# A change to a kernel

A Trainium2 kernel in raw Bass. Each change is traced through the code before it is run; then its result is given, and at the end why.

## The inputs

From the reference program:

~~~python
D_MODEL = 1024
BATCH = 1
SEQ = 128
DEPTH = 2
DEC_BATCH = 1
DEC_SEQ = 256
PAST_LEN = 128
GRID_W = 64
N_AB = (DEPTH + 1) // 2
N_C = DEPTH // 2
EPS = 1e-6
RW_HEADS = 8
RW_HEAD = 64
RW_DIM = RW_HEADS * RW_HEAD
W_LORA = 64
A_LORA = 64
G_LORA = 128
LNX_EPS = 64e-5
RW_IN = 3 * RW_DIM + W_LORA + A_LORA + G_LORA
RW_SPLITS = (RW_DIM, 2 * RW_DIM, 3 * RW_DIM, 3 * RW_DIM + W_LORA, 3 * RW_DIM + W_LORA + A_LORA)
MLA_HEADS = 4
QK_NOPE = 128
QK_ROPE = 64
QK_HEAD = QK_NOPE + QK_ROPE
V_HEAD = 128
Q_LORA = 256
KV_LORA = 128
MLA_DIM = MLA_HEADS * V_HEAD
MLA_IN = Q_LORA + KV_LORA + QK_ROPE
AB_IN = RW_IN + MLA_IN
ROPE_THETA = 10000.0
Q_BLOCK = 128
HY_SHORT = 3
HY_BANDS = 16
HY_EMB = 1 + 2 * HY_BANDS
HY_HIDDEN = 64
HY_TARGET = 1e-2
HY_FAST = 0.3
HY_SLOW = 1.5
PEER_KEYS = 128
PEER_N = PEER_KEYS * PEER_KEYS
PEER_HEADS = 8
PEER_DKEY = 256
PEER_TOPK = 16
TOKEN_BLOCK = 128
kernel_name = 'rwkv7_mla_hyena_peer_prefix_diffusion_step'
~~~

The reference program's inputs, by name, type and shape:

~~~text
x_prompt: float32 [1, 128, 1024]
x_sample: float32 [1, 256, 1024]
state_rwkv_fwd: float32 [1, 1, 8, 64, 64]
state_rwkv_bwd: float32 [1, 1, 8, 64, 64]
cache_mla_ckv: float32 [1, 1, 128, 128]
cache_mla_kpe: float32 [1, 1, 128, 64]
c: float32 [1, 1024]
c_ctx: float32 [1024]
norm_g: float32 [2, 2, 1024]
w_mod: float32 [2, 1024, 6144]
b_mod: float32 [2, 6144]
ab_w_in: float32 [1, 1024, 2240]
rw_mu: float32 [1, 1792]
rw_w0: float32 [1, 2, 512]
rw_w2: float32 [1, 2, 64, 512]
rw_a0: float32 [1, 2, 512]
rw_a2: float32 [1, 2, 64, 512]
rw_g2: float32 [1, 128, 512]
rw_k_k: float32 [1, 512]
rw_k_a: float32 [1, 512]
rw_r_k: float32 [1, 8, 64]
rw_lnx_g: float32 [1, 512]
rw_lnx_b: float32 [1, 512]
mla_q_norm: float32 [1, 256]
mla_q_up: float32 [1, 256, 768]
mla_kv_norm: float32 [1, 128]
mla_kv_up: float32 [1, 128, 1024]
mla_qn: float32 [1, 192]
mla_kn: float32 [1, 192]
ab_w_out: float32 [1, 1024, 1024]
hy_w_in: float32 [1, 1024, 3072]
hy_b_in: float32 [1, 3072]
hy_conv_w: float32 [1, 3, 3072]
hy_conv_b: float32 [1, 3072]
hy_f_w1: float32 [1, 33, 64]
hy_f_b1: float32 [1, 64]
hy_f_w2: float32 [1, 64, 64]
hy_f_b2: float32 [1, 64]
hy_f_w3: float32 [1, 64, 2048]
hy_f_freq: float32 [1, 64]
hy_bias: float32 [1, 1024]
hy_w_out: float32 [1, 1024, 1024]
peer_w_q: float32 [2, 1024, 2048]
peer_keys: float32 [2, 8, 2, 128, 128]
peer_u: float32 [2, 16384, 1024]
peer_v: float32 [2, 16384, 1024]
~~~

## The kernel

This version passes the check below. Parts that the changes do not touch are left out, as marked.

~~~python
from contextlib import ExitStack
from itertools import zip_longest
import numpy as np
import concourse.bass as bass
from concourse import mybir
F32 = mybir.dt.float32
U32 = mybir.dt.uint32
BF16 = mybir.dt.bfloat16
F32R = mybir.dt.float32r
ALU = mybir.AluOpType
ACT = mybir.ActivationFunctionType
AX = mybir.AxisListType
P = 128
D = 1024
KD = D // P
TILES = 3
T = TILES * P
# ... lines 18 to 20 left out
PAIRS = HEADS // 2
CH = 64
NCH = T // CH
MLA_HEADS = 4
QK = 192
KEYTILES = 4
SLOT = 4096
RING = 3
TOPK = 16
SIDES = 16
SLICE = 16
# ... lines 32 to 34 left out
BLOCKS = SLICE // STEPS
BUILD = 8
# ... lines 37 to 43 stand in the diff
JOB = {}
# ... lines 45 to 51 stand in the diff
for _j in range(N_JOBS):
    _uv = [_j - JOB[("uv", _l)] for _l in range(2) if 0 <= _j - JOB[("uv", _l)] < UVJOBS]
    _slot = _uv[0] % UVRING if _uv else _j % RING
    _same = [_i for _i in range(_j) if SLOT_OF[_i] == _slot]
    SLOT_OF.append(_slot)
# ... lines 57 to 66 stand in the diff
          ("norm1b", 6, 1), ("wk1", 28, 1), ("sel1", 1, 3), ("hot1", 6, 1), ("gate1b", (6, 7, 14, 15), 1)]
def plan_banks():
    used, first, groups = [0] * 8, {}, {}
    for stage, gs, n in STAGES:
        first[stage], groups[stage] = list(used), range(gs) if isinstance(gs, int) else gs
        for q in groups[stage]:
            used[q % 8] += n
    return first, groups
FIRST, GROUPS = plan_banks()
def use_of(stage, q, i=0):
    same = [g for g in GROUPS[stage] if g % 8 == q % 8]
    before = FIRST[stage][q % 8] + same.index(q)
# ... lines 79 to 90 left out
for _name, _n in [("mu", 14), ("k_k", 4), ("k_a", 4), ("r_k", 4), ("w0", 8), ("a0", 8), ("g", 32), ("b_mod", 96),
                  ("b_in", 24), ("conv_w", 72), ("conv_b", 24), ("bias", 8), ("f_b1", 1), ("f_b2", 1), ("freq", 1),
                  ("cond", 16)]:
# ... lines 94 to 97 left out
def build(nc, io):
    with ExitStack() as ctx:
        def sb(name, shape, dt=F32):
            return ctx.enter_context(nc.sbuf_tensor(name, shape, dt))
        sems = {}
        def s(name):
            if name not in sems:
                sems[name] = ctx.enter_context(nc.semaphore(name))
            return sems[name]
        ring = sb("ring", [P, RING, SLOT])
        x = sb("x", [P, TILES, D])
        cols = sb("cols", [P, N_COLS])
        modc = sb("modc", [P, 2, 48, 2])
        gsc = sb("gsc", [P, KD, 2])
        condT = sb("condT", [P, KD, 2])
        ident = sb("ident", [P, P])
        stacked = sb("stacked", [P, CH])
        iota = sb("iota", [P, P])
        rep16 = sb("rep16", [P, P * BUILD], BF16)
        ones = sb("ones", [P, P])
        headones = sb("headones", [P, P])
        stat = sb("stat", [P, 64])
        elast = sb("elast", [P, 2, PAIRS, NCH])
        coef = sb("coef", [P, PAIRS, NCH])
        shared = sb("shared", [P, 4480])
        masks = shared[:, 0:2048].rearrange("p (m c) -> p m c", m=16)
        ST = shared[:, 2048:3072].rearrange("p (s d m v) -> p s d m v", s=2, d=2, m=PAIRS)
        s0 = shared[0:64, 3072:4096].rearrange("v (d h k) -> v d h k", d=2, h=HEADS)
        scanmask = shared[:, 4096:4480]
# ... lines 127 to 130 left out
        with nc.sbuf_tensor("arena", [P, 27648], F32) as arena, nc.sbuf_tensor("hT", [P, KD, T], F32) as hT:
            pass
        wd = sb("wd", [P, 2, T, SLICE])
        xs = sb("xs", [P, 2, KD, T], F32R)
        us = sb("us", [P, 2, 2, D], F32R)
        vs = sb("vs", [P, 2, 2, D], F32R)
# ... lines 137 to 140 left out
        psum = ctx.enter_context(nc.psum_tensor("psum", [P, 8, 512], F32))
        def area(off, *shape):
            n = 1
            for d in shape:
                n *= d
            assert off + n <= 27648, (off, shape)
            a = arena[:, off:off + n]
            if len(shape) == 1:
                return a
            names = "abcd"[:len(shape)]
            return a.rearrange("p (%s) -> p %s" % (" ".join(names), " ".join(names)),
                               **{names[k]: shape[k] for k in range(len(shape) - 1)})
        rkv = area(0, 12, T)
# ... lines 154 to 162 left out
        q = area(mla0 + 4160, 3, MLA_HEADS, QK)
        kx = area(mla0 + 6464, KEYTILES, MLA_HEADS, QK)
        vx = area(mla0 + 9536, KEYTILES, MLA_HEADS, P)
        qTn = area(mla0 + 11584, MLA_HEADS, T)
        qTr = area(mla0 + 13120, MLA_HEADS, T)
        kTn = area(mla0 + 14656, MLA_HEADS, 4 * P)
        kTr = area(mla0 + 16704, MLA_HEADS, 4 * P)
# ... lines 170 to 172 left out
        rows = area(mla0 + 18752, N_ROWS)
        rope = area(mla0 + 19520, 2, 2, 32)
        rtmp = area(mla0 + 19648, 4, 2, MLA_HEADS, 32)
        assert mla0 + 19648 + 1024 <= 27648
        tilde = area(5376, 8, PAIRS, T)
        gateT = area(17664, PAIRS, T)
        kk = area(19200, PAIRS, T)
        ld = area(20736, PAIRS, T)
        cum = area(22272, PAIRS, T)
        cumx = area(23808, PAIRS, T)
# ... lines 183 to 185 left out
        assert [SLOT_OF[j] for j in SCRATCH] == [0, 1]
        def transients(base, sa):
            m = [base[:, 2560 + 512 * n:3072 + 512 * n] for n in range(10)]
            return [base[:, 0:2560].rearrange("p (n m c) -> p n m c", n=5, m=PAIRS)] + m + [
                base[:, 7680:7936], base[:, 7936:8192], sa]
# ... lines 191 to 197 stand in the diff
        ysq = area(tr0 + 2048, NCH, PAIRS, CH)
        zexp = area(tr0 + 3584, 2, PAIRS, P)
        vtok = area(tr0 + 4608, NCH, PAIRS, CH)
# ... lines 201 to 230 left out
        lo = area(17024, HEADS, TOPK)
        oh = area(17152, HEADS, TOPK, TOPK)
# ... lines 233 to 238 stand in the diff
        def landed(eng, job):
            eng.wait_ge(s("landed%d" % SLOT_OF[job]), 16 * LANDING[job])
        def bank_free(eng, stage, g, i=0):
            u = use_of(stage, g, i)
            if not (isinstance(u, int) and u == 0):
                eng.wait_ge(s("bank_free%d" % (g % 8)), u)
            return psum[:, g % 8, :]
        def bank_full(eng, stage, g, i=0):
            eng.wait_ge(s("bank_full%d" % (g % 8)), use_of(stage, g, i) + 1)
            return psum[:, g % 8, :]
        def full(ins, g):
            ins.then_inc(s("bank_full%d" % (g % 8)), 1)
        def copied(eng, stage, g, i=0):
            eng.wait_ge(s("bank_free%d" % (g % 8)), use_of(stage, g, i) + 1)
        def free(ins, g):
            ins.then_inc(s("bank_free%d" % (g % 8)), 1)
# ... lines 255 to 265 left out
        def tell(eng, ins, name, value):
            ins.then_inc(s(name), 1)
            eng.wait_ge(s(name), value)
# ... lines 269 to 303 left out
        def _(sp):
            for ap, src in [(x[:, 0, :], io["x_prompt"][0]),
# ... lines 306 to 309 left out
                sp.dma_start(ap, src).then_inc(s("inputs"), 16)
            def job_load(j, k, used):
                if used is not None:
                    sp.wait_ge(s("slot_used"), used)
# ... lines 314 to 325 left out
            for l in range(2):
                first = JOB[("uv", l)]
# ... lines 328 to 333 left out
        def _(pool):
            bank_full(pool, "norm0", 5)
            for ap, src in [(masks, io["masks"]), (rows, io["rows"].to_broadcast([P, N_ROWS])),
# ... lines 337 to 341 left out
                pool.dma_start(ap, src).then_inc(s("mixer_params"), 16)
# ... lines 343 to 361 left out
            pool.wait_ge(s("scan_done"), 1)
# ... lines 363 to 371 left out
        def _(pe):
# ... lines 373 to 381 stand in the diff
                    for k in range(KD):
                        ins = mm(b[0:2, :], condT[:, k, :], w[:, k, :], start=k == 0, stop=k == KD - 1)
                        if k == 0 and job > 0:
                            hand_back(ins)
                    full(ins, n)
                def columns(n):
# ... lines 388 to 395 stand in the diff
                    if n > 0:
                        columns(n - 1)
                columns(3)
            def norm_transposes(stage):
                for t in range(TILES):
                    pe.wait_ge(s("normed"), NORM_NO[stage] * TILES + t + 1)
                    for h in range(2):
                        b = bank_free(pe, stage, 2 * t + h)
                        for k in range(4):
                            ins = nc.tensor.transpose(b[:, k * P:(k + 1) * P],
                                                      (xn, xn2)[t % 2][:, (4 * h + k) * P:(4 * h + k + 1) * P], ident[:])
# ... lines 407 to 423 left out
            def out_product(l):
                for j in range(2):
                    job = JOB[("out", l)] + j
# ... lines 427 to 430 left out
            def gate_rows(stage, l):
                pe.wait_ge(s("gate_cols"), GATE_NO[stage] + 1)
                for c in range(2):
                    for h in range(2):
                        g = GROUPS[stage][2 * c + h]
                        b = bank_free(pe, stage, g)
                        for k in range(4):
                            ins = mm(b[:, k * P:(k + 1) * P], gate_bc[:, 8 * c + 4 * h + k, :], ident[:],
                                     start=True, stop=True)
                            if (c, h, k) == (0, 0, 0) and (stage[-1] == "b" or stage == "gate1"):
                                hand_back(ins)
# ... lines 442 to 449 stand in the diff
            for j in range(4):
                job = JOB[("in", 0)] + j
                landed(pe, job)
                w = slot(job).rearrange("p (k n) -> p k n", k=KD)
                for m in range(4 if j < 3 else 2):
                    feature_product("in0", 4 * j + m, w, slice(m * P, (m + 1) * P), back=j > 0 and m == 0)
            job = JOB[("in", 0)] + 4
            landed(pe, job)
            for t in range(TILES):
                token_product("in0", 14 + t, slot(job).rearrange("p (k n) -> p k n", k=KD), 448, t, back=t == 0)
            small = slot(JOB[("small", 0)])
            q_up = small[:, 0:1536].rearrange("p (k n) -> p k n", k=2)
# ... lines 462 to 502 left out
            for h in range(MLA_HEADS):
# ... lines 504 to 506 left out
                for t in range(TILES):
                    keys = slice(0, P) if t == 0 else slice(P, 4 * P)
# ... lines 509 to 531 left out
            for m in range(PAIRS):
                b = bank_free(pe, "knorm", m)
                full(mm(b[:, 0:T], headones[:], ld[:, m, :], start=True, stop=True), m)
            pe.wait_ge(s("lora_in"), 3)
            for d in range(2):
                for part in range(2):
                    for m in range(PAIRS):
                        g = 8 * d + 4 * part + m
                        b = bank_free(pe, "lora", g)
                        full(mm(b[:, 0:T], w2a2[:, d, m * P:(m + 1) * P], lora_rhs[:, part, :],
                                start=True, stop=True), g)
            for m in range(PAIRS):
                b = bank_free(pe, "lora", 16 + m)
                full(mm(b[:, 0:T], g2[:, m * P:(m + 1) * P], gd, start=True, stop=True), 16 + m)
            pe.wait_ge(s("mixer_params"), 16 * 8)
            for d in range(2):
                for h in range(2):
                    b = bank_free(pe, "state_in", 2 * d + h)
                    for n in range(2):
                        m = 2 * h + n
# ... lines 552 to 567 stand in the diff
                S = ST[:, 0 if stage == "scanp" else 1, d]
                def pairs(g, lhsT, rhs, n=P):
                    b = bank_free(pe, stage, sg(d, g), i)
                    for m in range(PAIRS):
                        ins = mm(b[:, m * n:(m + 1) * n], lhsT(m), rhs(m), start=True, stop=True)
                    full(ins, sg(d, g))
# ... lines 574 to 607 left out
                pe.wait_ge(s("state_ready%d" % d), i + (base + 1))
# ... lines 609 to 634 left out
                for m in range(PAIRS):
                    o = b[:, m * CH:(m + 1) * CH]
                    mm(o, ktok[:, m * P:(m + 1) * P], Vt[:, m * CH:(m + 1) * CH], start=True, stop=False)
                    ins = mm(o, btok[:, m * P:(m + 1) * P], SA[:, m * CH:(m + 1) * CH], start=False, stop=True)
                full(ins, sg(d, 25))
            for d in range(2):
                pe.wait_ge(s("state_ready%d" % d), 1)
            with pe.Fori(0, 2) as i:
                both(scan_item("scanp", i, d, 0) for d in range(2))
            for d in range(2):
                pe.wait_ge(s("state_ready%d" % d), 3)
                b = bank_free(pe, "state_out", d)
                for m in range(PAIRS):
                    ins = nc.tensor.transpose(b[0:64, m * P:(m + 1) * P], ST[:, 0, d, m, :], ident[:])
# ... lines 649 to 660 stand in the diff
            gate_rows("gate0", 0)
            for g in range(NCH, 2 * NCH):
                copied(pe, "yT", g)
            copied(pe, "att", 5, MLA_HEADS - 1)
            out_product(0)
            def peer(l):
# ... lines 667 to 670 left out
                for j in range(4):
                    job = JOB[("wq", l)] + j
                    landed(pe, job)
                    w = slot(job).rearrange("p (k n) -> p k n", k=KD)
                    for m in range(4):
                        feature_product("wk%d" % l, WQ[4 * j + m], w, slice(m * P, (m + 1) * P), back=m == 0)
                        if m == 0 and j > 0:
                            key_products(l, j - 1)
# ... lines 679 to 685 stand in the diff
                        ins = nc.tensor.transpose(b[:, n * P:(n + 1) * P], pick[:, n, :], ident[:])
                        if n == 0 and t == (TILES - 1, 0)[l]:
                            hand_back(ins)
                    full(ins, SELG[l])
# ... lines 690 to 704 left out
            def hot(l):
# ... lines 706 to 715 left out
                def products(out, a, b, start, stop, used=False):
                    for n, (ka, kb) in enumerate(((0, 0), (0, 1), (1, 0))):
                        ins = mm(out, a[ka], b[kb], start=start and n == 0, stop=stop and n == 2,
                                 skip_group_check=True)
                        if used and n == 0:
                            ins.then_inc(s("slot_used"), 1)
# ... lines 722 to 781 left out
            for j in range(6):
                job = JOB[("in", 1)] + j
# ... lines 784 to 860 left out
        def _(dve):
# ... lines 862 to 865 left out
            def rms(ss, n, count, eps=EPS):
                a = stat[:, ss:ss + n]
                V.tensor_scalar(a, a, 1.0 / count, eps, ALU.mult, ALU.add).then_inc(s("to_root"), 1)
# ... lines 869 to 891 left out
            def add_out(stage, gate, order):
                for n in (1, 3):
                    copied(dve, gate, GROUPS[gate][n])
                for g, t, h in order:
# ... lines 896 to 902 left out
                    ins = V.tensor_tensor(xs, xs, tmp, ALU.add)
                    if g == 5:
                        x_new[0] += 1
                        tell(dve, ins, "x_new", x_new[0])
# ... lines 907 to 909 left out
            L(V.memset(ones[:], 1.0))
            dve.wait_ge(s("cond_sig"), 1)
            cond = cols[:, COLS["cond"]:COLS["cond"] + 16].rearrange("p (k c) -> p k c", k=KD)
# ... lines 913 to 919 stand in the diff
            mu = cols[:, COLS["mu"]:COLS["mu"] + 14]
            L(V.tensor_scalar(stat[:, 32:46], mu, 0.5, None, ALU.mult))
            L(V.tensor_scalar(stat[:, 46:60], mu, -1.0, 1.0, ALU.mult, ALU.add))
            for g in range(14):
                dst = rkv[:, g, :] if g < 12 else (wdad, gd)[g - 12]
                pd = pad[:, g % 2, :]
                dve.wait_ge(s("bank_free%d" % (g % 8)), use_of("in0", g) + 1)
                L(V.tensor_tensor(padt[:, 1:386], pd[:, 0:385], pd[:, 2:387], ALU.add))
                L(V.tensor_scalar(padt[:, 1:386], padt[:, 1:386], stat[:, 32 + g:33 + g], None, ALU.mult))
                om = stat[:, 46 + g:47 + g]
                L(V.scalar_tensor_tensor(dst[:, 0:P], pd[:, 1:129], om, padt[:, 1:129], ALU.mult, ALU.add))
# ... lines 931 to 1012 left out
            for d in range(2):
# ... lines 1014 to 1019 left out
                tell(dve, V.tensor_tensor(cumx, cum, ld, ALU.subtract), "cums", d + 1)
                dve.wait_ge(s("decays"), d + 1)
                tr, ta, tb, tk = (tilde[:, 4 * d + n] for n in range(4))
                L(V.tensor_tensor(tr, tr, rkv[:, 0:4, :], ALU.mult))
# ... lines 1024 to 1027 left out
                for m in range(PAIRS):
                    L(V.tensor_scalar(lr[:, m, :], lr[:, m, :], -1.0, col("k_a", m), ALU.add, ALU.mult))
                kd = cum
                L(V.scalar_tensor_tensor(kd, lr, 1.0, rkv[:, 4:8, :], ALU.add, ALU.mult))
                L(V.tensor_tensor(tk, tk, kd, ALU.mult))
                if d == 0:
                    tell(dve, V.tensor_copy(gateT, kd), "dir_done", 1)
# ... lines 1035 to 1041 stand in the diff
                    L(ins)
            tell(dve, ins, "gate_free", 1)
            L(V.memset(ST[:, 0], 0.0))
            for g in range(4):
                d, h = g // 2, g % 2
                b = bank_full(dve, "state_in", g)
                free(V.tensor_copy(ST[:, 1, d, 2 * h:2 * h + 2, :], b[:, 0:2 * CH].rearrange("p (m c) -> p m c", m=2)), g)
                copied(dve, "state_in", g)
# ... lines 1050 to 1064 stand in the diff
                c = chunk
                def expand(n):
                    src = tilde[:, 4 * d + n]
                    L(V.tensor_copy(ex[0:64, n, :, 0:CH], src[0:64, :, bass.ts(c, CH)]))
                    V.tensor_copy(ex[64:P, n, :, CH:P], src[64:P, :, bass.ts(c, CH)]).then_inc(s("expanded%d" % d), 1)
# ... lines 1070 to 1073 left out
                dve.wait_ge(s("state_ready%d" % d), i + (base + 1))
# ... lines 1075 to 1086 left out
                V.tensor_tensor(blocks(TT), blocks(TT), eye, ALU.add).then_inc(s("t_ready%d" % d), 1)
# ... lines 1088 to 1092 left out
                for lev in range(1, 6):
# ... lines 1094 to 1103 left out
                    V.tensor_copy(stat[:, 62:63], ones[:, 0:1]).then_inc(s("t_ready%d" % d), 1)
# ... lines 1105 to 1117 left out
                else:
                    ins = V.tensor_copy(stat[:, 61:62], ones[:, 0:1])
                ins.then_inc(s("state_ready%d" % d), 1)
# ... lines 1121 to 1125 left out
            with dve.Fori(0, 4) as i:
                back = dve.snap(5 - i)
                enter(i * per + (c0 + 2 * per))
# ... lines 1129 to 1134 stand in the diff
            n = NCH * PAIRS
            mean, var = stat[:, 0:n], stat[:, n:2 * n]
            L(V.tensor_reduce(mean, yr, AX.X, ALU.add))
# ... lines 1138 to 1140 left out
            L(V.tensor_reduce(var, ysr, AX.X, ALU.add))
            rms(n, n, CH, LNX_EPS)
            L(V.tensor_tensor(ycr, ycr, bc(var, CH), ALU.mult))
# ... lines 1144 to 1156 stand in the diff
                free(V.tensor_tensor(vtok[:, c], b[:, 0:256].rearrange("p (m v) -> p m v", m=PAIRS), cf, ALU.mult), c)
# ... lines 1158 to 1169 stand in the diff
                norm("norm%db" % l, l, 1)
                for g, t in [(g, t) for g in range(4) for t in range(TILES)]:
# ... lines 1172 to 1239 left out
                def dense(g, tok, par):
                    dve.wait_ge(s("w_ready"), g + 1)
                    V.tensor_reduce(wd[:, par, bass.ds(tok, BUILD), :], psum[:, 7, 0:3 * SLICE * BUILD].rearrange(
                        "p (t m n) -> p t n m", t=BUILD, m=3), AX.X, ALU.add).then_inc(s("w_copied"), 1)
                def step(lin, sl, j, u, par, where):
# ... lines 1245 to 1248 left out
                    if build:
                        first = sl(SLICE * BUILD, SLICE * BUILD)
# ... lines 1251 to 1310 left out
            V.tensor_copy(stat[:, 62:63], ones[:, 0:1]).then_inc(s("slot_used"), 1)
            dve.wait_ge(s("slot_used"), JOB[("in", 1)] + 6)
# ... lines 1313 to 1377 left out
            V.tensor_copy(stat[:, 62:63], ones[:, 0:1]).then_inc(s("y_done"), 1)
        @block.scalar
        def _(act):
# ... lines 1381 to 1383 left out
            def root(ss, n):
                roots[0] += 1
                act.wait_ge(s("to_root"), roots[0])
                A(stat[:, ss:ss + n], stat[:, ss:ss + n], ACT.Sqrt).then_inc(s("rooted"), 1)
            def norm(stage, l, part):
# ... lines 1389 to 1395 left out
                tell(act, ins, "x_squares", no + 1)
                root(0, 3)
                act.wait_ge(s("gsc_ready"), no + 1)
                for t in range(TILES):
                    c = 0 if t == 0 else 1
                    for h in range(2):
                        b = bank_full(act, stage, 2 * t + h)
                        for j in range(4):
                            k = 4 * h + j
# ... lines 1405 to 1420 stand in the diff
                    row(n)
                    if n > 0:
                        columns(n - 1)
                columns(3)
            def gate_rows(stage):
                for c in range(2):
                    for h in range(2):
                        g = GROUPS[stage][2 * c + h]
                        b = bank_full(act, stage, g)
                        free(A(gate_row[:, c, 512 * h:512 * h + 512], b, ACT.Copy), g)
# ... lines 1431 to 1440 stand in the diff
                if g >= 2:
                    act.wait_ge(s("shifted"), g - 1)
                b = bank_full(act, "in0", g)
                L(A(pad[:, g % 2, 1:129], b[:, 0:P], ACT.Copy))
                free(A(pad[:, g % 2, 130:386], b[:, P:T], ACT.Copy), g)
            for t in range(TILES):
                b = bank_full(act, "in0", 14 + t)
                free(A(mla[:, t, :], b[:, 0:448], ACT.Copy), 14 + t)
# ... lines 1449 to 1476 left out
            for h in range(MLA_HEADS):
                if h > 0:
                    bank_full(act, "att", 4, h - 1)
                for t, (o, n) in enumerate(((0, 1), (1, 3), (4, 3))):
# ... lines 1481 to 1487 left out
                    A(stat[:, 60:61], ones[:, 0:1], ACT.Copy).then_inc(s("exps"), 1)
# ... lines 1489 to 1495 left out
            A(lora_rhs[64:P, 1, :], wdad[64:P, :], ACT.Copy).then_inc(s("lora_in"), 1)
# ... lines 1497 to 1500 left out
            for d in range(2):
                if d == 0:
                    act.wait_ge(s("kk_ready"), 1)
                else:
                    act.wait_ge(s("dir_done"), 1)
                for part, (dst, name) in enumerate(((ld, "w0"), (lr, "a0"))):
                    for m in range(PAIRS):
                        g = 8 * d + 4 * part + m
                        b = bank_full(act, "lora", g)
# ... lines 1510 to 1515 left out
                for n, (dst, src, sign) in enumerate((((tr, cum, 1.0), (ta, cumx, 1.0), (tb, cum, -1.0)),
                                                      ((tr, cumx, -1.0), (ta, cum, -1.0), (tb, cumx, 1.0)))[d]):
                    ins = A(dst, src, ACT.Exp, scale=sign)
# ... lines 1519 to 1524 stand in the diff
                free(A(gateT[:, m, :], b[:, 0:T], ACT.Copy), 16 + m)
            def scan_item(stage, i, d, base, chunk):
                ex, NT, NTm, Tm, TT, Pm, KT, RkT, RbT, ktok, btok, Vt, Xt, SA = scan_mem[d]
                for n, src in ((3, tilde[:, 4 * d + 3]), (4, rkv[:, 8:12, :])):
                    L(A(ex[0:64, n, :, 0:CH], src[0:64, :, bass.ts(chunk, CH)], ACT.Copy))
                    A(ex[64:P, n, :, CH:P], src[64:P, :, bass.ts(chunk, CH)], ACT.Copy).then_inc(s("expanded%d" % d), 1)
                yield
                for g, dst in ((1, NT), (5, ktok), (6, btok), (7, Vt)):
                    b = bank_full(act, stage, sg(d, g), i)
                    free(A(dst, b[:, 0:dst.shape[1]], ACT.Copy), sg(d, g))
                g = 8
                for lev in range(1, 6):
                    yield
                    b = bank_full(act, stage, sg(d, g), i)
                    free(A(Pm, b, ACT.Copy), sg(d, g))
# ... lines 1540 to 1544 left out
            for d in range(2):
                act.wait_ge(s("state_ready%d" % d), 1)
# ... lines 1547 to 1551 left out
            for d in range(2):
                b = bank_full(act, "state_out", d)
                free(A(s0[:, d].rearrange("v h k -> v (h k)"), b[0:64, :], ACT.Copy), d)
                copied(act, "state_out", d)
                A(stat[:, 60:61], ones[:, 0:1], ACT.Copy).then_inc(s("state_copied"), 1)
                act.wait_ge(s("state_copied"), d + 1)
            with act.Fori(0, 4) as i:
                back = act.snap(5 - i)
# ... lines 1560 to 1566 stand in the diff
                landed(act, JOB[("keys", l)])
                A(subkeys.rearrange("p a n -> p (a n)"), slot(JOB[("keys", l)])[:, 0:2048],
                  ACT.Copy).then_inc(s("subkeys_in"), 1)
                def scores(g):
                    for t in range(TILES):
                        b = bank_full(act, "wk%d" % l, KEYG[t][g])
                        free(A(sc[:, 4 * g:4 * g + 4, t, :], blocks(b), ACT.Copy), KEYG[t][g])
                for g in range(16):
                    b = bank_full(act, "wk%d" % l, WQ[g])
                    free(A(qT[:, g, :], b[:, 0:T], ACT.Copy), WQ[g])
                    if g > 0 and g % 4 == 0:
                        scores(g // 4 - 1)
# ... lines 1579 to 1585 stand in the diff
                    free(A(sel[:, 0:3, t * P:(t + 1) * P], b[:, 0:384].rearrange("p (n c) -> p n c", n=3), ACT.Copy),
                         SELG[l])
                j0 = JOB[("uv", l)]
                c0 = P * l
                A(xs[:, 0], hT[:], ACT.Copy).then_inc(s("x_hi"), 1)
                def u_part(u):
                    A(us[:, u % 2, 0, :], table(j0, u)[0], ACT.Copy).then_inc(s("u_hi"), 1)
                def step(lin, sl, j, u, par, where):
                    n = lin(STEPS, c0 + u)
                    if where != "end":
                        if u % 2 == 1:
                            job = j0 + (u + 1) // 2
                            act.wait_ge(s("landed%d" % SLOT_OF[job]), lin(16, 16 * LANDING[job]))
# ... lines 1599 to 1601 left out
                    A(vs[:, u % 2, 0, :], table(j0, u)[1], ACT.Copy).then_inc(s("v_hi"), 1)
                    act.wait_ge(s("h_ready"), n + 1)
                    at_least(act, "g_made", n - 1)
                    A(gel[:, u % 2, :], psum[:, 6, 0:T], ACT.Gelu_apprx_tanh).then_inc(s("gelu_done"), 1)
                    act.wait_ge(s("g_made"), n + 1)
                    A(gs[:, u % 2, 0, :], gw[:, u % 2, :], ACT.Copy).then_inc(s("g_hi"), 1)
                landed(act, j0)
                u_part(0)
                def first_dense(g, tok, par):
                    act.wait_ge(s("w_ready"), g + 1)
                    A(wd[:, 0, bass.ds(tok, BUILD), :], psum[:, 6 + par, 0:SLICE * BUILD].rearrange(
                        "p (t n) -> p t n", t=BUILD), ACT.Copy).then_inc(s("w_copied"), 1)
# ... lines 1614 to 1649 left out
def weight_jobs(w):
    n = -(-w.shape[1] // 512)
    out = np.zeros((n, P, KD, 512), np.float32)
    for j in range(n):
        part = w[:, 512 * j:512 * (j + 1)]
        out[j, :, :, :part.shape[1]] = part.reshape(KD, P, -1).transpose(1, 0, 2)
    return out.reshape(n, P, SLOT)
# ... lines 1657 to 1686 left out
    for L, o in ((P, 0), (2 * P, P)):
# ... lines 1688 to 1694 left out
def scan_masks():
    j, t = np.arange(P)[:, None] % CH, np.arange(P)[None, :] % CH
    out = []
    for d in range(2):
        for lev in range(6):
# ... lines 1700 to 1703 left out
            out.append(m)
    out += [j < t, j <= t, j > t, j >= t]
    return np.stack(out, 1).astype(np.float32)
def fill(n):
    return np.zeros((P, n), np.float32)
def kernel(**inputs):
# ... lines 1710 to 1712 left out
    f = np.float32
    zpos, window = hyena_constants()
# ... lines 1715 to 1721 stand in the diff
            small[:, 0:1536] = a["mla_q_up"][0].reshape(2, P, 768).transpose(1, 0, 2).reshape(P, 1536)
            small[:, 1536:2560] = a["mla_kv_up"][0]
# ... lines 1724 to 1730 stand in the diff
            win[:, 0:3072] = window.reshape(P, 3072)
            flt[0:64, 0:2048] = a["hy_f_w3"][0]
# ... lines 1733 to 1742 left out
        keys = fill(SLOT)
# ... lines 1744 to 1800 left out
~~~

## The check

Each version is built for the chip and then run in the instruction-level simulator with its race detector on. The run must end, and the outputs must be finite and agree with the reference within bounds. A version can fail by a data race, a semaphore race, a deadlock, NaN or inf, wrong values, a read of memory that it has not written, or a refusal by the build. The simulator fills memory that was never written with NaN and refuses most reads of bytes that still belong to an earlier tile.

## Change 1, to the kernel above

~~~diff
--- before.py
+++ after.py
@@ -37,7 +37,8 @@
 PER_STEP = T // BUILD // SLICE
 NG = T // BUILD
 UVJOBS = 64
-JOB_COUNTS = [[("mod", 12), ("in", 5), ("small", 1), ("scratch", 2), ("out", 2), ("keys", 1), ("wq", 4), ("mod1", 12),
+JOB_COUNTS = [[("mod", 4), ("in", 5), ("small", 1), ("mod0b", 8), ("scratch", 2), ("out", 2), ("keys", 1), ("wq", 4),
+               ("mod1", 12),
                ("uv", UVJOBS)],
               [("in", 6), ("window", 1), ("filter", 1), ("dft", 1), ("out", 2), ("keys", 1),
                ("wq", 4), ("uv", UVJOBS)]]
@@ -45,7 +46,7 @@
 N_JOBS = 0
 for _l, _jobs in enumerate(JOB_COUNTS):
     for _name, _n in _jobs:
-        JOB[("mod", 1) if _name == "mod1" else (_name, _l)] = N_JOBS
+        JOB[{"mod": "mod0", "mod1": "sel0"}.get(_name, _name), _l] = N_JOBS
         N_JOBS += _n
 SLOT_OF, BEFORE, LANDING = [], [], []
 SCRATCH = [JOB[("scratch", 0)], JOB[("scratch", 0)] + 1]
@@ -57,10 +58,10 @@
     BEFORE.append(_same[-1] if _same else -1)
     LANDING.append(len([_i for _i in _same if _i not in SCRATCH]) + 1)
 SCAN_GROUPS = tuple(sorted(8 * (_g // 4) + 4 * _d + _g % 4 for _d in range(2) for _g in range(26)))
-STAGES = [("mod0", 8, 3), ("norm0", 6, 1), ("in0", 17, 1), ("qkvT", 3, 1), ("up", 14, 1), ("headT", 16, 1),
-          ("att", 6, MLA_HEADS), ("knorm", 4, 1), ("lora", 20, 1), ("state_in", 4, 1), ("coef", 1, 1),
+STAGES = [("mod0", 8, 1), ("norm0", 6, 1), ("in0", 17, 1), ("qkvT", 3, 1), ("up", 14, 1), ("headT", 16, 1),
+          ("att", 6, MLA_HEADS), ("knorm", 4, 1), ("lora", 20, 1), ("state_in", 4, 1), ("mod0b", 8, 2),
           ("scanp", SCAN_GROUPS, 2), ("state_out", 2, 1), ("scans", SCAN_GROUPS, 4),
-          ("yT", 12, 1), ("gate0", 4, 1), ("out0", 6, 1), ("norm0b", 6, 1), ("wk0", 28, 1),
+          ("coef", (6,), 1), ("yT", 12, 1), ("gate0", 4, 1), ("out0", 6, 1), ("norm0b", 6, 1), ("wk0", 28, 1),
           ("sel0", 9, 3), ("hot0", 6, 1), ("gate0b", (6, 7, 14, 15), 1),
           ("norm1", 6, 1), ("in1", 24, 1), ("hid", 2, 1), ("filt", 12, 1), ("norm_f", 4, 1),
           ("filtF", 12, 1), ("zT", 6, 1), ("zF", 12, 1), ("conv", 8, 1), ("gate1", 4, 1), ("out1", 6, 1),
@@ -191,7 +192,7 @@
         scan_mem = [transients(arena[:, tr0:tr0 + 8192], area(tr0 + 8192, 256)), transients(flat, area(4608, 256))]
         y = area(1536, NCH, PAIRS, CH)
         lora_rhs = area(26880, 2, T)
-        bexp = area(26880, 2, P)
+        bexp = hT[:, 0, 0:256].rearrange("p (b n) -> p b n", b=2)
         bonus_w = area(0, PAIRS, T)
         lnx = area(tr0, 2, PAIRS, CH)
         yc = area(tr0 + 512, NCH, PAIRS, CH)
@@ -233,6 +234,8 @@
         pick = area(19200, 3, P)
         subkeys = area(20480, SIDES, P)
         modrow = area(22528, 2, 512)
+        MODROW = {"mod0": modrow, "sel0": modrow,
+                  "mod0b": hT[:].rearrange("p k t -> p (k t)")[:, 0:1024].rearrange("p (b n) -> p b n", b=2)}
         block = ctx.enter_context(nc.Block())
         def slot(job):
             return ring[:, SLOT_OF[job], :]
@@ -373,9 +376,9 @@
             mm = nc.tensor.matmul
             def hand_back(ins, jobs=1):
                 ins.then_inc(s("slot_used"), jobs)
-            def adaln_jobs(l, stage, i):
+            def adaln_jobs(stage, i):
                 def row(n):
-                    job = JOB[("mod", l)] + 4 * i + n
+                    job = JOB[(stage, 0)] + 4 * i + n
                     w = slot(job).rearrange("p (k n) -> p k n", k=KD)
                     landed(pe, job)
                     b = bank_free(pe, stage, n, i)
@@ -388,8 +391,10 @@
                     copied(pe, stage, n, i)
                     b = bank_free(pe, stage, 4 + n, i)
                     for m in range(4):
-                        ins = nc.tensor.transpose(b[:, 2 * m:2 * m + 2], modrow[0:2, n % 2, m * P:(m + 1) * P],
-                                                  ident[0:2, 0:2])
+                        ins = nc.tensor.transpose(b[:, 2 * m:2 * m + 2],
+                                                  MODROW[stage][0:2, n % 2, m * P:(m + 1) * P], ident[0:2, 0:2])
+                        if (stage, i, n, m) == ("mod0b", 1, 3, 0):
+                            hand_back(ins)
                     full(ins, 4 + n)
                 for n in range(4):
                     row(n)
@@ -442,8 +447,7 @@
                         full(ins, g)
             pe.wait_ge(s("inputs"), 16 * 8)
             pe.wait_ge(s("cond_ready"), 1)
-            for i in range(3):
-                adaln_jobs(0, "mod0", i)
+            adaln_jobs("mod0", 0)
             norm_transposes("norm0")
             copied(pe, "norm0", 4)
             copied(pe, "norm0", 5)
@@ -552,16 +556,9 @@
                         ins = nc.tensor.transpose(b[:, n * 64:(n + 1) * 64],
                                                   s0[:, d, 2 * m:2 * m + 2, :].rearrange("v h k -> v (h k)"),
                                                   ident[0:64, 0:64])
-                        if (d, h, n) == (0, 0, 0):
-                            hand_back(ins)
                     full(ins, 2 * d + h)
-            b = bank_free(pe, "coef", 0)
-            for n in range(PAIRS * NCH):
-                pe.wait_ge(s("bonus_exp"), n + 1)
-                ins = mm(b[:, n:n + 1], bexp[:, n % 2, :], ones[:, 0:1], start=True, stop=True)
-                if n < PAIRS * NCH - 1:
-                    ins.then_inc(s("bonus_mm"), 1)
-            full(ins, 0)
+            for i in range(2):
+                adaln_jobs("mod0b", i)
             def scan_item(stage, i, d, base):
                 ex, NT, NTm, Tm, TT, Pm, KT, RkT, RbT, ktok, btok, Vt, Xt, SA = scan_mem[d]
                 r_, a_, b_, k_, v_ = (ex[:, n] for n in range(5))
@@ -649,12 +646,19 @@
                 full(ins, d)
             with pe.Fori(0, 4) as i:
                 both(scan_item("scans", i, d, 2) for d in range(2))
+            b = bank_free(pe, "coef", 6)
+            for n in range(PAIRS * NCH):
+                pe.wait_ge(s("bonus_exp"), n + 1)
+                ins = mm(b[:, n:n + 1], bexp[:, n % 2, :], ones[:, 0:1], start=True, stop=True)
+                if n < PAIRS * NCH - 1:
+                    ins.then_inc(s("bonus_mm"), 1)
+            full(ins, 6)
             for part, name in enumerate(("vexp_ready", "yexp_ready")):
                 for c in range(NCH):
                     pe.wait_ge(s(name), c + 1)
                     b = bank_free(pe, "yT", NCH * part + c)
                     for m in range(PAIRS):
-                        ins = mm(b[:, m * CH:(m + 1) * CH], zexp[:, part, m, :], stacked[:], start=True, stop=True)
+                        ins = mm(b[:, m * CH:(m + 1) * CH], zexp[:, c % 2, m, :], stacked[:], start=True, stop=True)
                         if (part, c, m) == (0, 0, 0):
                             hand_back(ins, len(SCRATCH))
                     full(ins, NCH * part + c)
@@ -679,7 +683,7 @@
                 key_products(l, 3)
                 for t in range(TILES):
                     if l == 0:
-                        adaln_jobs(1, "sel0", t)
+                        adaln_jobs("sel0", t)
                     pe.wait_ge(s("picked%d" % l), t + 1)
                     b = bank_free(pe, "sel%d" % l, SELG[l], t)
                     for n in range(3):
@@ -913,7 +917,7 @@
             tell(dve, V.tensor_tensor(condT[:], condT[:], cond, ALU.mult), "cond_ready", 1)
             L(V.tensor_copy(rep16.rearrange("p (n t) -> p n t", t=BUILD), bc(iota[:], BUILD)))
             for n in range(4, 8):
-                copied(dve, "mod0", n, 2)
+                copied(dve, "mod0", n)
             norm("norm0", 0, 0)
             bank_full(dve, "norm0", 5)
             tell(dve, V.memset(pad, 0.0), "pad_zero", 1)
@@ -1035,7 +1039,6 @@
                 else:
                     L(V.tensor_tensor(gateT, gateT, kd, ALU.add))
             L(V.tensor_tensor(bonus_w, gateT, rkv[:, 0:4, :], ALU.mult))
-            L(V.memset(bexp, 0.0))
             for m in range(PAIRS):
                 ins = V.tensor_scalar(bonus_w[:, m, :], bonus_w[:, m, :], col("r_k", m), None, ALU.mult)
                 if m < PAIRS - 1:
@@ -1050,15 +1053,6 @@
             L(V.memset(y, 0.0))
             for d in range(2):
                 tell(dve, V.memset(scan_mem[d][0], 0.0), "state_ready%d" % d, 1)
-            for n in range(PAIRS * NCH):
-                m, c = n // NCH, n % NCH
-                if n >= 2:
-                    dve.wait_ge(s("bonus_mm"), n - 1)
-                L(V.tensor_copy(bexp[0:64, n % 2, 0:CH], bonus_w[0:64, m, c * CH:(c + 1) * CH]))
-                tell(dve, V.tensor_copy(bexp[64:P, n % 2, CH:P], bonus_w[64:P, m, c * CH:(c + 1) * CH]), "bonus_exp", n + 1)
-            b = bank_full(dve, "coef", 0)
-            free(V.tensor_copy(coef[:].rearrange("p m c -> p (m c)"), b[:, 0:PAIRS * NCH]), 0)
-            copied(dve, "coef", 0)
             def scan_item(stage, i, d, base, chunk, seq):
                 ex, NT, NTm, Tm, TT, Pm, KT, RkT, RbT, ktok, btok, Vt, Xt, SA = scan_mem[d]
                 S = ST[:, seq, d]
@@ -1129,6 +1123,7 @@
                 both(scan_item("scans", i, d, 2, (i + 2, back)[d], 1) for d in range(2))
             enter(c0 + 6 * per)
             bank_full(dve, "scans", sg(1, 25), 3)
+            L(V.memset(bexp, 0.0))
             tell(dve, V.memset(zexp, 0.0), "scan_done", 1)
             yr = y.rearrange("p c m v -> p (c m) v")
             ycr, ysr = (a.rearrange("p c m v -> p (c m) v") for a in (yc, ysq))
@@ -1144,13 +1139,9 @@
             dve.wait_ge(s("lnx_loaded"), 16 * 4)
             for m, op in ((0, ALU.mult), (1, ALU.add)):
                 L(V.tensor_tensor(yc, yc, lnx[:, m].unsqueeze(1).to_broadcast([P, NCH, PAIRS, CH]), op))
-            def expand_z(part, src, c, name):
-                if c > 0:
-                    bank_full(dve, "yT", NCH * part + c - 1)
-                L(V.tensor_copy(zexp[0:64, part, :, 0:CH], src(0)))
-                tell(dve, V.tensor_copy(zexp[64:P, part, :, CH:P], src(1)), name, c + 1)
-            for c in range(NCH):
-                expand_z(0, lambda h, c=c: rkv[64 * h:64 * h + 64, 8:12, c * CH:(c + 1) * CH], c, "vexp_ready")
+            bank_full(dve, "coef", 6)
+            free(V.tensor_copy(coef[:].rearrange("p m c -> p (m c)"), psum[:, 6, 0:PAIRS * NCH]), 6)
+            copied(dve, "coef", 6)
             for c in range(NCH):
                 b = bank_full(dve, "yT", c)
                 cf = coef[:, :, c:c + 1].to_broadcast([P, PAIRS, CH])
@@ -1158,12 +1149,21 @@
                 copied(dve, "yT", c)
                 L(V.tensor_tensor(yc[:, c], yc[:, c], vtok[:, c], ALU.add))
             copied(dve, "lora", 19)
+            def expand_y(c):
+                if c > 1:
+                    bank_full(dve, "yT", NCH + c - 2)
+                L(V.tensor_copy(zexp[0:64, c % 2, :, 0:CH], yc[0:64, c]))
+                tell(dve, V.tensor_copy(zexp[64:P, c % 2, :, CH:P], yc[64:P, c]), "yexp_ready", c + 1)
+            expand_y(0)
             for c in range(NCH):
-                expand_z(1, lambda h, c=c: yc[64 * h:64 * h + 64, c], c, "yexp_ready")
+                if c < NCH - 1:
+                    expand_y(c + 1)
                 g = NCH + c
                 b = bank_full(dve, "yT", g)
                 free(V.tensor_tensor(hT[:, 0:4, c * CH:(c + 1) * CH], b[:, 0:256].rearrange("p (m v) -> p m v", m=PAIRS),
                                      gateT[:, :, c * CH:(c + 1) * CH], ALU.mult), g)
+            for n in range(4, 8):
+                copied(dve, "mod0b", n, 1)
             gate_columns("gate0", 0, 2)
             add_out("out0", "gate0", [(3 * j + t, t, j) for j in range(2) for t in range(TILES)])
             def peer(l):
@@ -1405,16 +1405,16 @@
                             ins = A(hT[:, k, t * P:(t + 1) * P], b[:, j * P:(j + 1) * P], ACT.Identity,
                                     bias=modc[:, l, 24 * part + k, c:c + 1], scale=gsc[:, k, c:c + 1])
                         free(ins, 2 * t + h)
-            def adaln_jobs(l, stage, i):
+            def adaln_jobs(l, stage, i, first):
                 def row(n):
                     if n > 1:
                         bank_full(act, stage, 2 + n, i)
                     b = bank_full(act, stage, n, i)
-                    free(A(modrow[0:2, n % 2, :], b[0:2, :], ACT.Copy), n)
+                    free(A(MODROW[stage][0:2, n % 2, :], b[0:2, :], ACT.Copy), n)
                 def columns(n):
                     b = bank_full(act, stage, 4 + n, i)
                     for m in range(4):
-                        j = 16 * i + 4 * n + m
+                        j = 4 * (first + n) + m
                         ins = A(modc[:, l, j, :], b[:, 2 * m:2 * m + 2], ACT.Identity, bias=col("b_mod", 48 * l + j))
                     free(ins, 4 + n)
                 for n in range(4):
@@ -1431,10 +1431,7 @@
             act.wait_ge(s("inputs"), 16 * 8)
             cond = cols[:, COLS["cond"]:COLS["cond"] + 16].rearrange("p (k c) -> p k c", k=KD)
             A(condT[:], cond, ACT.Sigmoid).then_inc(s("cond_sig"), 1)
-            for i in range(3):
-                if i > 0:
-                    bank_full(act, "mod0", 7, i - 1)
-                adaln_jobs(0, "mod0", i)
+            adaln_jobs(0, "mod0", 0, 0)
             norm("norm0", 0, 0)
             act.wait_ge(s("pad_zero"), 1)
             for g in range(14):
@@ -1519,6 +1516,10 @@
                     if n < 2:
                         L(ins)
                 tell(act, ins, "decays", d + 1)
+            for i in range(2):
+                if i > 0:
+                    bank_full(act, "mod0b", 7, i - 1)
+                adaln_jobs(0, "mod0b", i, 4 + 4 * i)
             act.wait_ge(s("gate_free"), 1)
             for m in range(PAIRS):
                 b = bank_full(act, "lora", 16 + m)
@@ -1560,7 +1561,23 @@
                 enter(i * per + (c0 + 2 * per))
                 both(scan_item("scans", i, d, 2, (i + 2, back)[d]) for d in range(2))
             enter(c0 + 6 * per)
+            act.wait_ge(s("scan_done"), 1)
+            for n in range(PAIRS * NCH):
+                m, c = n // NCH, n % NCH
+                if n >= 2:
+                    act.wait_ge(s("bonus_mm"), n - 1)
+                L(A(bexp[0:64, n % 2, 0:CH], bonus_w[0:64, m, c * CH:(c + 1) * CH], ACT.Copy))
+                A(bexp[64:P, n % 2, CH:P], bonus_w[64:P, m, c * CH:(c + 1) * CH], ACT.Copy).then_inc(s("bonus_exp"), 1)
             root(24, 24)
+            for c in range(NCH):
+                if c > 1:
+                    bank_full(act, "yT", c - 2)
+                for h in range(2):
+                    ins = A(zexp[64 * h:64 * h + 64, c % 2, :, CH * h:CH * h + CH],
+                            rkv[64 * h:64 * h + 64, 8:12, c * CH:(c + 1) * CH], ACT.Copy)
+                    if h == 0:
+                        L(ins)
+                ins.then_inc(s("vexp_ready"), 1)
             gate_rows("gate0")
             def peer(l):
                 norm("norm%db" % l, l, 1)
@@ -1579,7 +1596,7 @@
                 scores(3)
                 for t in range(TILES):
                     if l == 0:
-                        adaln_jobs(1, "sel0", t)
+                        adaln_jobs(1, "sel0", t, 4 * t)
                     act.wait_ge(s("shifted_tops"), 3 * l + t + 1)
                     A(pick[:, 2, :], pick[:, 2, :], ACT.Exp).then_inc(s("tops_exp"), 1)
                     b = bank_full(act, "sel%d" % l, SELG[l], t)
@@ -1715,7 +1732,8 @@
     jobs = []
     for l in range(2):
         if l == 0:
-            jobs.append(weight_jobs(a["w_mod"][0]))
+            mod = weight_jobs(a["w_mod"][0])
+            jobs.append(mod[0:4])
             w = a["ab_w_in"][0]
             jobs += [weight_jobs(w[:, :1792]), weight_jobs(w[:, 1792:])]
             small = fill(SLOT)
@@ -1724,7 +1742,7 @@
             small[0:64, 2560:3584] = a["rw_w2"][0].transpose(1, 0, 2).reshape(64, 1024)
             small[64:P, 2560:3584] = a["rw_a2"][0].transpose(1, 0, 2).reshape(64, 1024)
             small[:, 3584:4096] = a["rw_g2"][0]
-            jobs += [small[None], np.zeros((2, P, SLOT), np.float32), weight_jobs(a["ab_w_out"][0])]
+            jobs += [small[None], mod[4:12], np.zeros((2, P, SLOT), np.float32), weight_jobs(a["ab_w_out"][0])]
         else:
             jobs.append(weight_jobs(a["hy_w_in"][0]))
             win, flt, dft = fill(SLOT), fill(SLOT), fill(SLOT)
~~~

### Trace

1. The diff, hunk by hunk.
 - JOB_COUNTS: "mod" goes from 12 jobs to 4, and "mod0b" (8 jobs) is added after "small". JOB keys become ("mod0",0), ("mod0b",0), ("sel0",0).
 - STAGES: mod0 repeats once. "mod0b" (8 groups, 2 repeats) comes after state_in. coef moves behind scans and onto bank 6.
 - Memory: bexp moves into hT[:,0,0:256], and MODROW["mod0b"] is the first 1024 words of hT.
 - PE: adaln_jobs is keyed by stage, with an extra hand_back at ("mod0b",1,3,0). The state_in hand_back is removed, mod0b is inserted after state_in, coef moves after the scans, and zexp is indexed by c % 2.
 - DVE: the mod0 wait is changed, the bonus expansions are removed, the bexp memset moves after the scans, coef is evacuated from bank 6, expand_y is new, and waits on mod0b are added.
 - ACT: adaln_jobs gains `first`, mod0b is inserted after the decays, and bonus and V expansions are added after the scans.
 - Host: the weights are reordered to match the jobs.

2. Job numbers. mod0 is 0-3, in 4-8, small 9, mod0b 10-17, scratch 18-19, out 20-21, keys 22, wq 23-26, sel0 27-38. Before the change scratch was also 12+5+1 = 18 and 19. With `_j % RING` the slots are 18→0 and 19→1, so `assert [SLOT_OF[j] for j in SCRATCH] == [0, 1]` holds. The host list is mod[0:4], four plus one "in" jobs, small, mod[4:12], two zero jobs, out. This is the same order, so no job receives the wrong weights.

3. Does every job still get one hand_back around mod0b? Row 0 of mod0b is job 10, and `if k == 0 and job > 0: hand_back(ins)` returns small (9). Rows for jobs 11 to 17 return 10 to 16, and the transpose at (1, 3, 0) returns 17. The removed state_in hand_back returned small when small was the last job before scratch. The counts balance: 9 through 17 are nine returns, eight by rows and one by the transpose. The last reads of small, the g2 products of lora 16-19, precede row 0 in PE order, and the Trainium skill's TensorE page says matmuls complete in program order. This closes.

4. Modulation columns. mod0 with first=0 writes j = 4n+m, that is 0..15. These are shift k and scale 8+k of part 0, which norm0 needs. mod0b with first 4 and 8 writes 16..31 and 32..47. All 48 columns are covered once. `copied(dve, "mod0", n)` now uses repeat 0, the only one. This closes.

5. Bank 0 use numbers, by plan_banks. Before lora: mod0 1, norm0 1, in0 (0, 8, 16) 3, qkvT 1, up (0, 8) 2, headT (0, 8) 2, att 4, knorm 1, a total of 15. lora groups 0, 8 and 16 are uses 15, 16 and 17. state_in group 0 is use 18. mod0b group 0 is uses 19 and 20. The stage order in the table, lora, state_in, mod0b, agrees with PE's program order. Does it also agree with ACT's program order?

6. PE order around this point. `for m in range(PAIRS): b = bank_free(pe, "lora", 16 + m)` and `full(mm(...g2...), 16 + m)` come first. Then, after mixer_params, comes `b = bank_free(pe, "state_in", 2 * d + h)` with the transposes and `full(ins, 2 * d + h)`. Only after all four state_in groups comes `for i in range(2): adaln_jobs("mod0b", i)`.
 - For lora 16, PE needs bank_free0 >= 17. ACT frees lora 0 and 8 in its d = 0 and d = 1 passes, which gives 17, so this proceeds and brings bank_full0 to 18.
 - For state_in 0, PE needs bank_free0 >= 18. That eighteenth free must be the evacuation of lora 16.

7. Who frees lora 16? The printed line is ACT's `free(A(gateT[:, m, :], b[:, 0:T], ACT.Copy), 16 + m)`. It sits after `act.wait_ge(s("gate_free"), 1)`. In the new code, between the d loop that ends in `tell(act, ins, "decays", d + 1)` and that gate_free wait, stands `for i in range(2): ... adaln_jobs(0, "mod0b", i, 4 + 4 * i)`. So ACT must complete all of mod0b before it frees lora 16.

8. ACT's first mod0b step is row(0), i = 0: n > 1 is false, then `b = bank_full(act, stage, n, i)`. That is bank_full0 >= use_of + 1 = 20. PE has made 18 increments on bank 0 (uses 0 to 17). Increments 19 (state_in) and 20 (mod0b row 0) are both behind PE's wait on bank_free0 >= 18, where the value stands at 17.

9. Could another engine break the cycle? DVE frees bank 0 for state_in 0 only after `bank_full(dve, "state_in", g)`, which needs bank_full0 >= 19, so DVE waits behind PE too. DVE's earlier work includes `tell(dve, ins, "gate_free", 1)`, which needs decays at 2. ACT signals that before mod0b, so DVE passes and then stops at state_in. An early gate_free does not help, because ACT has not reached its wait. use_of's tail is left out, but for integer repeats the numbers must count uses in STAGES order, and lora 16 and state_in 0 share bank 0 under `g % 8`. Any counting that protects lora 16 from state_in gives the same cycle. Banks 1 to 3 have the same pattern, with lora 17-19 and state_in 1-3.
 The cycle is therefore PE (bank_free0, 18) → ACT (bank_full0, 20) → PE. No timing avoids it, since each engine's stream is in program order.

10. Remaining places, briefly. The ring slots come next. Scratch d = 1 lives in ring slots 0 and 1 (`transients(flat, ...)`, with the definition of flat left out). Jobs 15 and 16 of mod0b occupy slots 0 and 1. After state_in, DVE runs `L(V.memset(y, 0.0))` and then `memset(scan_mem[d][0], 0.0)`. No printed wait covers mod0b's reads. If execution got there, slot 0 could be overwritten while job 15 was landing or being read. That would be a race, but DVE cannot get there because it stops at state_in.

11. hT as modrow. ACT writes hT words 0:1024 in mod0b. The earlier readers of hT are PE's in0 products, and ACT has since waited on bank_full for every in0 group, so they have completed. bexp is memset by DVE after `bank_full(dve, "scans", sg(1, 25), 3)`, which PE issues after mod0b. ACT waits scan_done before writing it. These close and come later anyway.

12. coef and zexp. ACT's bonus step n waits bonus_mm >= n - 1 from n = 2, and PE signals after each product but the last. At n = 23 the wait is 22, which is available. ACT waits "yT" c - 2 before refilling zexp[c % 2]. For c = 5 that is yT group 3, whose bank 3 does not depend on later work. expand_y(c) waits NCH + c - 2, and expand_y(0) and expand_y(1) reuse buffers whose V products DVE saw full through bank_full yT 0..5. No fault here.

13. Weighing. The cycle of steps 6 to 9 is certain on every schedule and comes before the ring-slot hazard of step 10. Work before it (mod0, norm0, in0, att, lora) shows no new fault in the printed lines. The forecast is a deadlock, with PE at the first state_in group and ACT at the first mod0b row.

Verdict before the run: it deadlocks (chance of passing: 3 in 100).

### Result

The version deadlocked.

~~~text
DeadlockException: Deadlock detected!
simulate(): machine quiescent with 29 timeline(s) still parked — deadlock:
  core 0 I-15359: parked on SemWait { wait: SyncWait { sync_type: semaphore, id: 113, ant_name: Some("bank_full0"), wait_mode: sem_ge_imm, wait_value: Some(20), wait_reg: None }, receive_overhead_ns: 8 }
  core 0 I-17246: parked on SemWait { wait: SyncWait { sync_type: semaphore, id: 104, ant_name: Some("slot_used"), wait_mode: sem_ge_reg, wait_value: None, wait_reg: Some("SP_tmp_70") }, receive_overhead_ns: 0 }
  core 0 I-253: parked on SemWait { wait: SyncWait { sync_type: semaphore, id: 109, ant_name: Some("bank_free1"), wait_mode: sem_ge_reg, wait_value: None, wait_reg: Some("Pool_tmp_250") }, receive_overhead_ns: 35 }
  core 0 I-7824: parked on SemWait { wait: SyncWait { sync_type: semaphore, id: 113, ant_name: Some("bank_full0"), wait_mode: sem_ge_imm, wait_value: Some(19), wait_reg: None }, receive_overhead_ns: 7 }
[cut]
~~~

## Trying a fix

Steps 6 to 9 found it: ACT's parked I-15359 wants `bank_full0` at 20, mod0b's first row, ahead of the lora 16 free; I-7824 wants 19, state_in 0, so is likely DVE. ACT must free lora 16-19 first. Step 10's reuse of slots 0 and 1 then needs a DVE wait.

~~~diff
--- before.py
+++ after.py
@@ -1052,4 +1052,5 @@
                 copied(dve, "state_in", g)
             L(V.memset(y, 0.0))
+            bank_full(dve, "mod0b", 2, 1)
             for d in range(2):
                 tell(dve, V.memset(scan_mem[d][0], 0.0), "state_ready%d" % d, 1)
@@ -1517,12 +1518,12 @@
                         L(ins)
                 tell(act, ins, "decays", d + 1)
+            act.wait_ge(s("gate_free"), 1)
+            for m in range(PAIRS):
+                b = bank_full(act, "lora", 16 + m)
+                free(A(gateT[:, m, :], b[:, 0:T], ACT.Copy), 16 + m)
             for i in range(2):
                 if i > 0:
                     bank_full(act, "mod0b", 7, i - 1)
                 adaln_jobs(0, "mod0b", i, 4 + 4 * i)
-            act.wait_ge(s("gate_free"), 1)
-            for m in range(PAIRS):
-                b = bank_full(act, "lora", 16 + m)
-                free(A(gateT[:, m, :], b[:, 0:T], ACT.Copy), 16 + m)
             def scan_item(stage, i, d, base, chunk):
                 ex, NT, NTm, Tm, TT, Pm, KT, RkT, RbT, ktok, btok, Vt, Xt, SA = scan_mem[d]
~~~

ACT now follows the bank order lora, state_in, mod0b, so PE gets its eighteenth free of bank 0. The new DVE wait is met by row 2 of repeat 1, the product of job 16, which follows job 15's; DVE has freed state_in before it, so no new cycle arises. The remaining risk is a left-out reader or writer of the `hT` words that mod0b borrows, or a left-out count. Passing is the likelier outcome. Chance of passing: 82 in 100.

The patched version passed the check.

The run confirms that freeing lora 16 to 19 before ACT's mod0b removes the deadlock; the patched version was not run on a chip. The patch cures it. It gives up ACT's mod0b work before `gate_free`. No run tested the DVE wait alone. That wait also holds back `state_ready0`; it could stand between the two memsets, as step 10 puts only scratch d = 1 in the ring slots.

## Why change 1 failed

The rule comes from the code: each engine's stream waits in program order, and streams that share counted banks must take the uses of a bank in one order. Before the change, ACT freed lora 16 to 19 right after the decays, ahead of any later bank use. Ring slots 0 and 1 last held `in` jobs, whose in0 products had ended. A chip would hang too; the Trainium skill's hang page names an unsatisfiable set of semaphore waits as a cause.

The trace in hindsight. The forecast was right. Steps 6 to 8 decided it, and step 9 gave DVE's place in it. Step 6 rests on left-out lines for the frees of lora 0 and 8, step 9 on the left-out tail of use_of, and step 4 on unseen lines for the scale columns. Step 10, which admits that the definition of flat is left out, names a second hazard that the failing run could not reach. The patched version orders it with `bank_full(dve, "mod0b", 2, 1)`, so the products of jobs 15 and 16 end before DVE clears the scratch. No run shows what happens without that wait.

To carry over. When a block of producer and consumer work is inserted into several engines' streams over shared counted banks, check, for each wait on the new block, that no free which the producer needs before the awaited work stands behind that wait, either in the waiting engine's own stream or through another engine that waits on it.
